# A change to a kernel

A Trainium2 kernel in Tile for eight cores. Each change is traced through the code before it is run; then its result is given, and at the end why.

## The inputs

From the reference program:

~~~python
D_MODEL = 2048
BATCH = 1
SEQ = 256
DEPTH = 1
CTX_LEN = 256
GRID_W = 64
N_BRANCH = 4
BRANCH_W = D_MODEL // N_BRANCH
GROUP_W = 128
N_GROUPS = BRANCH_W // GROUP_W
N_IN_SLICES = 8
IN_W = N_IN_SLICES * BRANCH_W
POOL_WINDOWS = (2, 4, 8, 16)
CHUNK = 128
CONV_W = 4
LRU_C = 8.0
NA_HEADS = N_GROUPS
NA_HEAD_DIM = GROUP_W
NA_WIN_R = 8
NA_WIN_C = 16
D_FF = -(-(8 * D_MODEL) // (3 * 256)) * 256
EPS = 1e-6
NEG_INF = -1e30
kernel_name = "hybrid_pool_sgu_rglru_natten_gated_merge"
_drawn_inputs = setup_float32
def setup_float32(seed: int = 0) -> dict:
    key = jax.random.key(0)
    ks = jax.random.split(key, 32)
    f32 = jnp.float32
    D = D_MODEL
    def nrm(k, shape, std):
        return jax.random.normal(k, shape, f32) * std
    a_c = jax.random.uniform(ks[21], (DEPTH, 2, BRANCH_W), f32, 0.9, 0.999)
    a_base = a_c ** (1.0 / LRU_C)
    return {
        "x": nrm(ks[0], (BATCH, SEQ, D), 1.0),
        "c": nrm(ks[1], (BATCH, D), 1.0),
        "ctx": nrm(ks[2], (BATCH, CTX_LEN, D), 1.0),
        "c_ctx": nrm(ks[3], (D,), 1.0),
        "w_mod": nrm(ks[4], (DEPTH, D, 6 * D), 0.5 * D ** -0.5),
        "b_mod": nrm(ks[5], (DEPTH, 6 * D), 0.02),
        "g_mix": 1.0 + nrm(ks[6], (DEPTH, D), 0.02),
        "g_ffn": 1.0 + nrm(ks[7], (DEPTH, D), 0.02),
        "g_final": 1.0 + nrm(ks[8], (D,), 0.02),
        "w_in": nrm(ks[9], (DEPTH, D, IN_W), D ** -0.5),
        "w_pool": nrm(ks[10], (DEPTH, N_GROUPS, GROUP_W, GROUP_W), GROUP_W ** -0.5),
        "pool_scale": 1.0 + nrm(ks[11], (DEPTH, BRANCH_W), 0.1),
        "gmlp_ln_g": 1.0 + nrm(ks[12], (DEPTH, BRANCH_W), 0.02),
        "w_sp": nrm(ks[13], (DEPTH, N_GROUPS, CHUNK, CHUNK), CHUNK ** -0.5),
        "b_sp": 1.0 + nrm(ks[14], (DEPTH, N_GROUPS, CHUNK), 0.1),
        "conv_w": nrm(ks[15], (DEPTH, CONV_W, BRANCH_W), CONV_W ** -0.5),
        "conv_b": nrm(ks[16], (DEPTH, BRANCH_W), 0.02),
        "w_rg": nrm(ks[17], (DEPTH, 2, N_GROUPS, GROUP_W, GROUP_W), GROUP_W ** -0.5),
        "b_rg": nrm(ks[18], (DEPTH, 2, BRANCH_W), 0.1),
        "w_ig": nrm(ks[19], (DEPTH, 2, N_GROUPS, GROUP_W, GROUP_W), GROUP_W ** -0.5),
        "b_ig": nrm(ks[20], (DEPTH, 2, BRANCH_W), 0.1),
        "lru_lam": jnp.log(a_base) - jnp.log1p(-a_base),
        "rpb": nrm(ks[22], (DEPTH, NA_HEADS, 2 * NA_WIN_R - 1, 2 * NA_WIN_C - 1), 0.1),
        "w_branch": nrm(ks[23], (DEPTH, N_BRANCH, BRANCH_W, D), BRANCH_W ** -0.5),
        "w_gate": nrm(ks[24], (DEPTH, D, N_BRANCH, D), D ** -0.5),
        "w_out": nrm(ks[25], (DEPTH, D, D), D ** -0.5),
        "w_ffn_gate": nrm(ks[26], (DEPTH, D, D_FF), D ** -0.5),
        "w_ffn_up": nrm(ks[27], (DEPTH, D, D_FF), D ** -0.5),
        "w_ffn_down": nrm(ks[28], (DEPTH, D_FF, D), D_FF ** -0.5),
    }
def setup_float32(seed=0):
    import zlib
    import numpy as np
    out = dict(_drawn_inputs(seed))
    spreads = {}
    factors = {'g_mix': 5.79,
     'g_ffn': 33.597,
     'g_final': 23.021,
     'pool_scale': 14.576,
     'gmlp_ln_g': 67.16,
     'b_sp': 14.015,
     'b_rg': 23.971,
     'b_ig': 20.673,
     'rpb': 200.0,
     'conv_b': 10.387}
    for name, (base, spread) in spreads.items():
        noise = np.random.default_rng([zlib.crc32(name.encode()), seed]).standard_normal(out[name].shape)
        drawn = base * np.exp(spread * noise) if base else spread * noise
        out[name] = __import__('jax').numpy.asarray(drawn.astype(out[name].dtype))
    for name, factor in factors.items():
        out[name] = (out[name] * factor).astype(out[name].dtype)
    return out
def setup_inputs():
    return {k: jnp.asarray(v).astype(jnp.bfloat16) for k, v in setup_float32(0).items()}
~~~

## The kernel

This version passes the check below. Parts that the changes do not touch are left out, as marked.

~~~python
from contextlib import ExitStack
from concourse import mybir
import concourse.bass as bass
AF = mybir.ActivationFunctionType
OP = mybir.AluOpType
BF = mybir.dt.bfloat16
F32 = mybir.dt.float32
ET = mybir.EngineType
AX = ("core_a", "core_b", "hbm")
GX = ("core_a", "core_b")
G8 = [list(range(8))]
EPS = 1e-6
NEG = -1e30
FB = 704
def input_shard_spec():
    return {
        "ctx": (None, AX, None),
        "w_gate": (None, None, None, AX),
        "w_branch": (None, None, None, AX),
        "w_out": (None, None, AX),
        "w_ffn_gate": (None, None, AX),
        "w_ffn_up": (None, None, AX),
# ... lines 23 to 37 left out
def kernel(tc, ins, outs):
    nc = tc.nc
    V, S, PE, PL, SP = nc.vector, nc.scalar, nc.tensor, nc.gpsimd, nc.sync
    es = ExitStack()
    with es:
# ... lines 43 to 46 left out
        def bank(dt=F32):
            return psp.tile([128, 512] if dt == F32 else [128, 1024], dt, name="ps", tag="ps")
        hx = keep.tile([128, 8, 516], BF, name="hx")
        cx = keep.tile([128, 8, 512], BF, name="cx")
        m1g = keep.tile([128, 8, 4, 2], F32, name="m1g")
        m2g = keep.tile([128, 8, 4], F32, name="m2g")
        stg = keep.tile([128, 8, 4], F32, name="stg")
        ag = [keep.tile([128, 8, 6 + h, 128], BF, name=f"ag{h}") for h in range(2)]
# ... lines 55 to 61 left out
        incs = {}
        def send(i, dst, src, a2a=False):
            pat = "R p S f -> S p R f" if a2a else "R p f -> S p R f"
            if len(dst.shape) == 4:
                dst = dst.rearrange("p r a b -> p r (a b)")
            kw = {"rearrange": pat} if a2a else {"repeat": pat}
            incs[i] = (cc.remote_dma_broadcast_einops(dst, src, remote_sem=cc.sems[i], **kw), dst)
        def wait(i):
            inc, dst = incs[i]
            cc.wait_inc(cc.sems[i], inc, acquire=[dst])
# ... lines 72 to 75 left out
        xcn = ring.tile([128, 2, 2048], BF, name="rg", tag="rg")
        xc, xn = xcn[0:64, 0, :], xcn[0:64, 1, :]
        S.dma_start(out=xcn[32:64, 0, :], in_=ins["ctx"][0])
        vr1 = keep.tile([48, 128], BF, name="vr1")
        S.dma_start(out=vr1[0:16, :], in_=rows(ins["c"][0]))
        S.dma_start(out=vr1[16:32, :], in_=rows(ins["c_ctx"][:]))
        S.dma_start(out=vr1[32:48, :], in_=rows(ins["g_mix"][0]))
        ident = keep.tile([128, 128], BF, name="ident")
# ... lines 84 to 86 left out
        epst = keep.tile([128, 1], F32, name="epst")
        V.memset(epst[:], EPS)
        ones = keep.tile([128, 128], BF, name="ones")
        V.memset(ones[:], 1.0)
        tab = keep.tile([128, 3, 8], F32, name="tab")
# ... lines 92 to 96 left out
        cv = keep.tile([128, 3, 1], F32, name="cv")
        V.tensor_copy(cv[:], tab[:, :, bass.ds(pv, 1)])
        hw, hh, fl = cv[:, 0, :], cv[:, 1, :], cv[:, 2, :]
        vr2 = keep.tile([26, 128], BF, name="vr2")
        vr4 = keep.tile([8, 128], BF, name="vr4")
        vr3 = keep.tile([4, 128], BF, name="vr3")
        VC1 = keep.tile([128, 48], F32, name="VC1")
        VC2 = keep.tile([128, 38], F32, name="VC2")
        tiny = keep.tile([128, 2], F32, name="tiny")
        scr = keep.tile([1, 128], BF, name="scr")
        with tc.manual_schedule(engines={ET.PE, ET.SP, ET.Pool, ET.DVE, ET.Activation}):
            nthr = [0]
            def hold(ap):
                i = nthr[0]
                nthr[0] += 1
                SP.dma_start(out=scr[0:1, i * 2:i * 2 + 2], in_=ap[0:1, 0:2])
            hist = []
            def load(out, in_, probe, depth=3):
                if len(hist) >= depth and len(hist) % 2 == 0:
                    hold(hist[-depth])
                SP.dma_start(out=out, in_=in_)
                hist.append(probe)
            wgd = ins["w_gate"][0].rearrange("(k p) n c -> p k n c", p=128)
            gw = [ring.tile([128, 16, 256], BF, name="rg", tag="rg")]
# ... lines 121 to 125 left out
            for i in range(2):
                w = ring.tile([128, 8, 512], BF, name="rg", tag="rg")
# ... lines 128 to 134 left out
            T = st(1) * 1536 + st(2) * 512 + st(4) * 1536 + st(5) * 512 - st(7) * 1024
# ... lines 136 to 142 left out
            ss = keep.tile([64, 4], F32, name="ss")
            CUT = 1152
            S.activation(xn[:, 0:CUT], xc[:, 0:CUT], AF.Square, accum_out=ss[:, 0:1])
            V.tensor_tensor_reduce(xn[:, CUT:2048], xc[:, CUT:2048], xc[:, CUT:2048], 1.0, 0.0, OP.mult, OP.add, ss[:, 1:2])
            V.tensor_tensor(ss[:, 2:3], ss[:, 0:1], ss[:, 1:2], op=OP.add)
            S.activation(ss[:, 3:4], ss[:, 2:3], AF.Sqrt, scale=1.0 / 2048, bias=epst[0:64, :])
            V.reciprocal(ss[:, 3:4], ss[:, 3:4])
            for q in range(2):
                V.tensor_scalar(xn[:, q * 1024:q * 1024 + 1024], xc[:, q * 1024:q * 1024 + 1024], ss[:, 3:4], None, op0=OP.mult)
            pst = bank(BF)
            PE.transpose(pst[:, 0:48], vr1[:, :], ident[0:48, 0:48])
            V.tensor_copy(VC1[:], pst[:, 0:48])
            th32 = p1.tile([128, 32], F32, name="th32")
            S.activation(th32[:], VC1[:, 0:32], AF.Tanh, scale=0.5)
            pb = bank(BF)
            for k in range(16):
                PE.transpose(pb[:, k * 64:k * 64 + 64], xn[:, k * 128:k * 128 + 128], ident[0:64, 0:64])
            pbv = pb[:].rearrange("p (k s t) -> p k s t", k=16, s=2)
            xs = p1.tile([128, 16, 32], BF, name="xs", tag="sel")
            cs_ = p1.tile([128, 16, 32], BF, name="cs_", tag="cs")
            V.tensor_copy(xs[:], pbv[:, :, 0, :])
            send(0, hx[:, :, 0:512], xs[:].rearrange("p a b -> p (a b)"))
            sc = keep.tile([128, 2, 16], BF, name="sc")
            V.scalar_tensor_tensor(sc[:].rearrange("p a b -> p (a b)"), th32[:], 1.0, VC1[:, 0:32], op0=OP.add, op1=OP.mult)
            S.activation(tiny[:, 1:2], epst[:], AF.Sqrt)
            hold(xs[0:1, 0, 0:16])
            wf = p1.tile([128, 16, 2, FB], BF, name="wf")
            win_d = ins["w_in"][0].rearrange("(k p) c -> p k c", p=128)
            winw = wf[:].rearrange("p k u c -> p (k u c)")[:, 0:8192].rearrange("p (k c) -> p k c", k=16)
            def load_win(k0, k1):
                for c, off in ((0, offP), (256, offQ)):
                    SP.dma_start(out=winw[:, k0:k1, c:c + 256], in_=win_d[:, k0:k1, bass.ds(off, 256)])
            load_win(0, 4)
            m1 = p1.tile([128, 4, 2], F32, name="m1")
            negI = p1.tile([128, 128], BF, name="negI")
# ... lines 178 to 181 left out
            D = p1.tile([128, 2, 128], F32, name="D", tag="D")
            PL.iota(D[:], pattern=[[128, 2], [-1, 128]], base=0, channel_multiplier=1,
                    allow_small_or_imprecise_dtypes=True)
            tt = p1.tile([128, 128], F32, name="tt", tag="tt")
            PL.iota(tt[:], pattern=[[1, 128]], base=0, channel_multiplier=0, allow_small_or_imprecise_dtypes=True)
            zc = p1.tile([128, 2, 260], BF, name="zc", tag="zc")
# ... lines 188 to 199 left out
            V.scalar_tensor_tensor(m1[:], pm[:, 0:8].rearrange("p (a b) -> p a b", b=2), 0.5,
                                   VC2[:, 34:38].unsqueeze(2).broadcast_to([128, 4, 2]), op0=OP.mult, op1=OP.add)
            send(1, m1g[:].rearrange("p r a b -> p r (a b)"), m1[:].rearrange("p a b -> p (a b)"))
            hold(m1[:].rearrange("p a b -> p (a b)").bitcast(BF))
            load_win(4, 8)
            load_win(8, 12)
            load_win(12, 16)
            xo = p1.tile([128, 2, 256], BF, name="xo", tag="lsum")
            SP.dma_start(out=xo[:], in_=ins["x"][0].rearrange("(t p) d -> p t d", p=128)[:, :, bass.ds(pd * 256, 256)])
            wpool = p1.tile([128, 128], BF, name="wpool")
            wsp = p1.tile([128, 128], BF, name="wsp")
            wrg = p1.tile([128, 128], BF, name="wrg")
            wig = p1.tile([128, 128], BF, name="wig")
            bspb = p1.tile([128, 128], BF, name="bspb")
            biasT = p1.tile([128, 4, 64], BF, name="biasT")
            def load256(view):
                w = ring.tile([128, 16, 256], BF, name="rg", tag="rg")
                for q in range(2):
                    load(w[:, q * 8:q * 8 + 8, :], view[:, q * 8:q * 8 + 8, :], w[0:1, q * 8, 0:16])
                return w
# ... lines 220 to 224 left out
            hT = p1.tile([128, 16, 256], BF, name="hT", tag="hT")
            cT = p1.tile([128, 16, 256], BF, name="cT", tag="cT")
            A1 = p1.tile([128, 2, 16], F32, name="A1")
# ... lines 228 to 230 left out
            def modulate(s, ks):
                src, dst = ((hx, hT), (cx, cT))[s]
                for k in ks:
                    o_ = dst[:, k, :].rearrange("p (r t) -> p r t", r=8)
                    i_ = src[:, :, k * 32:k * 32 + 32]
                    bias = m1g[:, k // 4, k % 4, s:s + 1]
                    if k % 3 == 2 and (s == 0 or k > 8):
                        S.activation(o_, i_, AF.Identity, scale=A1[:, s, k:k + 1], bias=bias)
                    else:
                        V.tensor_scalar(o_, i_, A1[:, s, k:k + 1], bias, op0=OP.mult, op1=OP.add)
            modulate(0, range(16))
            S.copy(cs_[:], pbv[:, :, 1, :])
            send(2, cx[:], cs_[:].rearrange("p a b -> p (a b)"))
            wait(2)
            hold(cs_[0:1, 0, 0:16])
# ... lines 246 to 252 left out
            hoff = p1.tile([128, 3], F32, name="hoff")
# ... lines 254 to 258 left out
            cnt = p1.tile([128, 128], F32, name="cnt", tag="cnt")
            rcn = p1.tile([128, 128], F32, name="rcn", tag="rcn")
            lo = p1.tile([128, 128], F32, name="lo", tag="lo")
# ... lines 262 to 265 left out
            bm = p1.tile([128, 2, 128], F32, name="bm", tag="bm")
            band = p1.tile([128, 2, 128], BF, name="band")
            be = p1.tile([128, 2, 128], F32, name="be", tag="be")
            V.tensor_scalar(bm[:], D[:], hoff[:, 1:2], None, op0=OP.is_ge)
            V.scalar_tensor_tensor(bm[:], D[:], hw, bm[:], op0=OP.is_lt, op1=OP.mult)
            V.scalar_tensor_tensor(be[:], D[:], 0.0, cnt[:].unsqueeze(1).broadcast_to([128, 2, 128]), op0=OP.is_equal, op1=OP.mult)
            V.tensor_tensor(band[:], bm[:], be[:], op=OP.subtract)
            dg = p1.tile([128, 4, 128], BF, name="dg", tag="dg")
            for i in range(4):
                V.tensor_scalar(dg[:, i, :], ident[:], VC2[:, 24 + i:25 + i], None, op0=OP.mult)
            lk = p1.tile([128, 3], F32, name="lk")
            S.activation(lk[:, 0:1], VC2[:, 31:32], AF.Softplus, scale=-1.0)
            V.tensor_scalar(lk[:, 0:1], lk[:, 0:1], -4.0, None, op0=OP.mult)
            V.tensor_scalar(lk[:, 1:3], VC2[:, 29:31], 0.5, None, op0=OP.mult)
# ... lines 280 to 286 left out
            sx = p1.tile([128, 2, 2, 2, 2, 128], BF, name="sx", tag="b4")
# ... lines 288 to 294 left out
            V.tensor_copy(sxv[:, :, 1], sxv[:, :, 0])
            send(3, rx, sx[:].rearrange("p a b h t c -> p (a b h) (t c)"), a2a=True)
            hold(sx[0:1, 1, 1, 1, 1, 0:16])
            gw.append(load256(wgd[:, :, 1, :]))
            gw.append(ring.tile([128, 16, 256], BF, name="rg", tag="rg"))
# ... lines 300 to 306 left out
            st6 = p1.tile([128, 2, 6], F32, name="st6")
            mv = p1.tile([128, 2, 2], F32, name="mv")
# ... lines 309 to 312 left out
            V.reciprocal(mv[:, :, 1], mv[:, :, 1])
            send(15, stg[:], mv[:].rearrange("p a b -> p (a b)"))
            for rr in range(2):
                bt = biasT[rr * 64:rr * 64 + 64]
# ... lines 317 to 320 left out
            gth = keep.tile([128, 4, 2, 256], BF, name="gth")
            gstate = [0, None]
            def fill(m):
                for _ in range(m):
                    i = gstate[0]
                    if i == 128:
                        return
                    n, cb, k = i // 32, i // 16 % 2, i % 16
                    if k == 0:
                        gstate[1] = bank()
                    PE.matmul(gstate[1][:, 0:256], gw[n][:, k, cb * 128:cb * 128 + 128], hT[:, k, :], start=k == 0, stop=k == 15)
                    if k == 15:
                        S.activation(gth[:, n, cb, :], gstate[1][:, 0:256], AF.Tanh, scale=0.5)
                    gstate[0] += 1
            wait(3)
# ... lines 336 to 343 left out
            sel = p1.tile([128, 3, 2, 128], BF, name="sel", tag="sel")
            hv = p1.tile([128, 3, 128], BF, name="hv")
            uq = p1.tile([128, 256], BF, name="uq", tag="uq")
            cs = p1.tile([128, 3, 2, 128], BF, name="cs", tag="cs")
            stl = p1.tile([128, 2], F32, name="stl")
            sq = p1.tile([128, 2, 2, 2, 2, 128], BF, name="sq", tag="c4")
# ... lines 350 to 352 left out
            V.tensor_copy(sq[:, 1].rearrange("p g h t c -> p (g h t c)"), sq[:, 0].rearrange("p g h t c -> p (g h t c)"))
            send(5, rc, sq[:].rearrange("p x g h t c -> p (x g h) (t c)"), a2a=True)
            V.tensor_copy(sel[:].rearrange("p k t c -> p k (t c)"), rx[:, bass.ds(g3, 3), :])
            wait(5)
# ... lines 357 to 362 left out
            ssw = [ring.tile([128, 8, 512], BF, name="rg", tag="rg") for _ in range(2)]
            def load_ss(k0, k1):
                w = ssw[k0 // 8][:, k0 % 8:k0 % 8 + k1 - k0, :]
                load(w, wmod[:, k0:k1, bass.ds(pd * 512 + 6144, 512)], w[0:1, 0, 0:16])
# ... lines 367 to 374 left out
            kT = p1.tile([128, 512], BF, name="kT", tag="kT")
            qT = p1.tile([128, 128], BF, name="qT")
            zv = p1.tile([128, 512], BF, name="zv", tag="zv")
            wspT = p1.tile([128, 128], BF, name="wspT")
            uT = p1.tile([128, 128], BF, name="uT")
            gl = p1.tile([128, 256], BF, name="gl", tag="gl")
            glh = p1.tile([128, 2, 256], BF, name="glh")
            lg = p1.tile([128, 256], BF, name="lg", tag="lg")
            gq = p1.tile([128, 256], F32, name="gq")
            nmx = p1.tile([128, 3], F32, name="nmx")
            pr = p1.tile([128, 512], BF, name="pr", tag="pr")
            prT = p1.tile([128, 4, 128], BF, name="prT", tag="prT")
            ys = p1.tile([128, 640], BF, name="ys", tag="ys")
            sg = p1.tile([128, 128], F32, name="sg", tag="tt")
            po = p1.tile([128, 128], BF, name="po")
            lrA = p1.tile([128, 4, 512], F32, name="lrA", tag="cT")
            lrB = p1.tile([128, 4, 512], F32, name="lrB", tag="lrB")
            thr, thi, t2, aa = (lrA[:, i, :] for i in range(4))
            av, sqt, hf, hbk = (lrB[:, i, :] for i in range(4))
            X, C = slice(256, 512), slice(0, 256)
            def conv(s, w):
                for i in range(4):
                    PE.matmul(pz[:, w], dg[:, i, :], zc[:, s, i:i + 256], start=i == 0, stop=i == 3)
                S.activation(zv[:, w], pz[:, w], AF.Identity, bias=VC2[:, 28:29])
            def lru_gates(w):
                PE.matmul(pR[:, w], wrg[:], zv[:, w], start=True, stop=True)
                PE.matmul(pI[:, w], wig[:], zv[:, w], start=True, stop=True)
                S.activation(thr[:, w], pR[:, w], AF.Tanh, scale=0.5, bias=lk[:, 1:2])
                S.activation(av[:, w], thr[:, w], AF.Exp, scale=lk[:, 0:1], bias=lk[:, 0:1])
                S.activation(t2[:, w], thr[:, w], AF.Tanh, scale=lk[:, 0:1], bias=lk[:, 0:1])
                S.activation(thi[:, w], pI[:, w], AF.Tanh, scale=0.5, bias=lk[:, 2:3])
            def lru_v(w):
                V.tensor_tensor(aa[:, w], av[:, w], av[:, w], op=OP.mult)
                V.scalar_tensor_tensor(aa[:, w], aa[:, w], 1.0, t2[:, w], op0=OP.add, op1=OP.mult)
# ... lines 409 to 451 left out
            V.scalar_tensor_tensor(thi[:, X], thi[:, X], 1.0, zv[:, X], op0=OP.add, op1=OP.mult)
            V.tensor_reduce(nmx[:, 0:1], pS[:], axis=mybir.AxisListType.X, op=OP.max, negate=True)
            lru_gates(C)
            V.tensor_scalar(gq[:], gq[:], 0.044715, 1.0, op0=OP.mult, op1=OP.add)
            V.tensor_tensor(gq[:], gq[:], lg[:], op=OP.mult)
            lru_v(C)
            S.activation(pr[:], pS[:], AF.Exp, bias=nmx[:, 0:1], accum_out=nmx[:, 1:2])
            S.activation(gq[:], gq[:], AF.Tanh, scale=0.7978845608028654)
            V.scalar_tensor_tensor(thi[:, C], thi[:, C], 1.0, zv[:, C], op0=OP.add, op1=OP.mult)
            for w in (C, X):
                S.activation(sqt[:, w], aa[:, w], AF.Sqrt, scale=-1.0)
            V.reciprocal(nmx[:, 2:3], nmx[:, 1:2])
            V.tensor_scalar(pr[:], pr[:], nmx[:, 2:3], None, op0=OP.mult)
# ... lines 465 to 476 left out
            S.copy(prT[:].rearrange("p a b -> p (a b)"), pP[:, 0:512])
            S.activation(ys[:, 256:384], pY[:, 128:256], AF.Copy, scale=VC2[:, 32:33])
            V.scalar_tensor_tensor(thi[:, C], thi[:, C], 0.5, sqt[:, C], op0=OP.mult, op1=OP.mult)
            V.tensor_tensor_scan(hbk[:, 0:256][:, ::-1], av[:, 0:256][:, ::-1], thi[:, 0:256][:, ::-1], 0.0, op0=OP.mult, op1=OP.add)
# ... lines 481 to 490 left out
            V.tensor_tensor(ys[:, 384:640], hf[:, X], hbk[:, X], op=OP.add)
            send(4, yg, ys[:])
            fgd = ins["w_ffn_gate"][0].rearrange("(k p) c -> p k c", p=128)
            fud = ins["w_ffn_up"][0].rearrange("(k p) c -> p k c", p=128)
            wfl = [((0, 256), u, k0, k1) for u, k0, k1 in ((0, 0, 4), (0, 4, 8), (1, 0, 8), (0, 8, 16), (1, 8, 16))]
            wfl += [((256, 704), u, q * 8, q * 8 + 8) for q in range(2) for u in range(2)]
            def load_wf(n, free=True):
                for _ in range(n):
                    (c0, c1), u, k0, k1 = wfl.pop(0)
                    o_, i_ = wf[:, k0:k1, u, c0:c1], (fgd, fud)[u][:, k0:k1, c0:c1]
                    if free:
                        SP.dma_start(out=o_, in_=i_)
                    else:
                        load(o_, i_, wf[0:1, k0, u, c0:c0 + 16])
# ... lines 505 to 507 left out
            wo = ring.tile([128, 16, 256], BF, name="rg", tag="rg")
            def load_wo(k0, k1):
                load(wo[:, k0:k1, :], ins["w_out"][0].rearrange("(k p) c -> p k c", p=128)[:, k0:k1, :], wo[0:1, k0, 0:16])
            load_wo(0, 8)
            fill(128)
            xoT = keep.tile([128, 2, 256], BF, name="xoT")
# ... lines 514 to 518 left out
            lsum = p1.tile([128, 4, 256], BF, name="lsum", tag="lsum")
            ygv = yg.rearrange("p (g d) f -> p g d f", d=2)
            gfb = keep.tile([128, 256], BF, name="gfb")
            SP.dma_start(out=gfb[:], in_=ins["g_final"][bass.ds(pd * 256, 256)].partition_broadcast(128))
            def merge(h):
                prod = p1.tile([128, 2, 2, 2, 128], F32, name="prod", tag="b4")
                md = p1.tile([128, 2, 128], BF, name="md", tag=f"md{h}")
# ... lines 526 to 539 left out
                V.tensor_tensor(md[:], prod[:, 0, 0], prod[:, 1, 0], op=OP.add)
                send(6 + h, mgg[h], md[:].rearrange("p a b -> p (a b)"))
                hold(md[0:1, 0, 0:16])
                if h == 0:
# ... lines 544 to 547 left out
            def mod2(ks):
                for k in ks:
                    for j in range(4):
                        PE.matmul(pm2[:, j:j + 1], ssw[k // 8][:, k % 8, j * 128:j * 128 + 128], sc[:, 0, k:k + 1],
                                  start=k == 0 and j == 0, stop=k == 15 and j == 3)
# ... lines 553 to 559 left out
            merge(1)
            mod2(range(15, 16))
            m2 = p1.tile([128, 4], F32, name="m2")
            V.scalar_tensor_tensor(m2[:], pm2[:, 0:4], 0.5, VC2[:, 16:20], op0=OP.mult, op1=OP.add)
            send(8, m2g[:], m2[:])
            pm1b = bank()
            for j in range(2):
                for k in range(16):
                    PE.matmul(pm1b[:, j:j + 1], g1w[:, k, j * 128:j * 128 + 128], sc[:, 0, k:k + 1], start=k == 0, stop=k == 15)
            gt1 = p1.tile([128, 2], F32, name="gt1")
            V.scalar_tensor_tensor(gt1[:], pm1b[:, 0:2], 0.5, VC2[:, 20:22], op0=OP.mult, op1=OP.add)
            V.tensor_scalar(gt1[:], gt1[:], 0.5, None, op0=OP.mult)
            wm = bank()
            for _ in range(8):
                PE.matmul(wm[:], ident[:], wb[:, 0:2, :].rearrange("p a b -> p (a b)"), start=True, stop=True)
            xm = [p1.tile([128, 2, 128], BF, name=f"xm{h}") for h in range(2)]
            def outproj(h):
                pq = bank()
                for q in range(2):
                    for cb in range(2):
                        for kb in range(q * 8, q * 8 + 8):
                            PE.matmul(pq[:, cb * 128:cb * 128 + 128], wo[:, kb, cb * 128:cb * 128 + 128],
                                      mgg[h][:, kb // 2, kb % 2, :], start=kb == 0 and cb == 0, stop=kb == 15 and cb == 1)
                for cb in range(2):
                    V.scalar_tensor_tensor(xm[h][:, cb, :], pq[:, cb * 128:cb * 128 + 128], gt1[:, cb:cb + 1],
                                           xoT[:, cb, h * 128:h * 128 + 128], op0=OP.mult, op1=OP.add)
                send(9 + h, xg[h], xm[h][:].rearrange("p a b -> p (a b)"))
                hold(xm[h][0:1, 1, 0:16])
                load_wf(1)
            wait(6)
            wait(7)
            outproj(0)
            outproj(1)
            for i in (8, 9, 10):
                wait(i)
            m2f = m2g[:].rearrange("p a b -> p (a b)")
            A2 = p1.tile([128, 16], F32, name="A2")
            V.scalar_tensor_tensor(A2[:], m2f[:, 16:32], 1.0, VC2[:, 0:16], op0=OP.add, op1=OP.mult)
            load_wf(5, False)
            wdt = [ring.tile([128, 16, 256], BF, name="rg", tag="rg") for _ in range(3)]
            g2w = ring.tile([128, 16, 256], BF, name="rg", tag="rg")
            wd5 = p1.tile([128, 4, 256], BF, name="wd5")
            fdd = ins["w_ffn_down"][0].rearrange("(r f) c -> r f c", f=FB)
            def load_g2(q):
                load(g2w[:, q * 8:q * 8 + 8, :], wmod[:, q * 8:q * 8 + 8, bass.ds(pd * 256 + 10240, 256)], g2w[0:1, q * 8, 0:16], 4)
            for r in range(8):
                i, o = divmod(r, 3)
                if r >= 6:
                    load_g2(r - 6)
                load(wdt[i][:, o * 5:o * 5 + 5, :], fdd[r, 0:640, :].rearrange("(j p) c -> p j c", p=128), wdt[i][0:1, o * 5, 0:16], 4)
            for e in range(2):
                SP.dma_start(out=wd5[e * 64:e * 64 + 64], in_=fdd[:, 640:704, :].rearrange("(r e) p c -> p r e c", e=2)[:, :, e, :])
            wft = p1.tile([128, 16, 2, 64], BF, name="wft", tag="hT")
            bgu = p1.tile([128, 12], F32, name="bgu")
            act = [p1.tile([128, 6, 128], BF, name=f"act{h}", tag=("lsum", "ys")[h]) for h in range(2)]
            xA = [p1.tile([128, 16, 130], BF, name=f"xA{h}", tag=t) for h, t in ((0, "lrB"), (1, "cT"))]
            rB = [p1.tile([128, 128], F32, name=f"rB{h}", tag=("tt", "cnt")[h]) for h in range(2)]
            sqr = [None, None]
            def ffn_in(h):
                V.tensor_copy(xA[h][:, :, 128:129], m2f[:, 0:16].unsqueeze(2))
                for k in range(16):
                    V.tensor_scalar(xA[h][:, k, 0:128], xg[h][:, k // 2, k % 2, :], A2[:, k:k + 1], None, op0=OP.mult)
                sqr[h] = p1.tile([128, 8, 256], BF, name="sqr", tag=("c4", "b4")[h])
                S.activation(sqr[h][:], xg[h].rearrange("p r a b -> p r (a b)"), AF.Square)
                PL.tensor_tensor(sqr[h][:, 0:4], sqr[h][:, 0:4], sqr[h][:, 4:8], op=OP.add)
            pjk = {}
            def ffn_pair(j0, h, kh):
                if kh == 0:
                    for j in (j0, j0 + 1):
                        pjk[h, j] = bank()
                for u in range(2):
                    for k in range(kh * 8, kh * 8 + 8):
                        for j in (j0, j0 + 1):
                            PE.matmul(pjk[h, j][:, u * 256:u * 256 + 129], wf[:, k, u, j * 128:j * 128 + 128], xA[h][:, k, 0:129],
                                      start=k == 0 and u == 0, stop=k == 15 and u == 1)
            def ffn_four(h, kh):
                if kh == 0:
                    pjk[h, 4] = bank()
                for u in range(2):
                    for k in range(kh * 8, kh * 8 + 8):
                        PE.matmul(pjk[h, 4][:, u * 256:u * 256 + 129], wf[:, k, u, 512:640], xA[h][:, k, 0:129],
                                  start=k == 0 and u == 0, stop=k == 15 and u == 1)
            def row_scale(g):
                pr2 = bank()
                for k in range(8):
                    PE.matmul(pr2[:, 0:128], ones[:], sqr[g][:, k // 2, k % 2 * 128:k % 2 * 128 + 128], start=k == 0, stop=k == 7)
                S.activation(rB[g][:], pr2[:, 0:128], AF.Sqrt, scale=1.0 / 2048, bias=epst[:])
                V.reciprocal(rB[g][:], rB[g][:])
            def ffn_up(h, js):
                for j in js:
                    pp = pjk[h, j] if j < 5 else bank()
                    if j == 4:
                        ffn_four(h, 1)
                    if j == 5:
                        for k in range(16):
                            PE.matmul(pp[:, 0:129], wft[:, k].rearrange("p u c -> p (u c)"), xA[h][:, k, 0:129],
                                      start=k == 0, stop=k == 15)
                    t1 = p1.tile([128, 2, 128], F32, name="t1", tag=("D", "bm")[j % 2])
                    s1 = p1.tile([128, 128], F32, name="s1", tag=("rcn", "lo")[j % 2])
                    if j < 5:
                        ppv = pp[:].rearrange("p (u t) -> p u t", u=2)
                        if h == 0:
                            V.tensor_copy(bgu[:, 2 * j:2 * j + 2], ppv[:, :, 128])
                        V.tensor_tensor(t1[:], ppv[:, :, 0:128], rB[h][:].unsqueeze(1).broadcast_to([128, 2, 128]), op=OP.mult)
                        S.activation(s1[:], t1[:, 0], AF.Silu, bias=bgu[:, 2 * j:2 * j + 1])
                        V.scalar_tensor_tensor(act[h][:, j, :], t1[:, 1], bgu[:, 2 * j + 1:2 * j + 2], s1[:], op0=OP.add, op1=OP.mult)
                    else:
                        for u in range(2):
                            ps_ = slice(u * 64, u * 64 + 64)
                            if h == 0:
                                V.tensor_copy(bgu[0:64, 10 + u:11 + u], pp[ps_, 128:129])
                            V.tensor_tensor(t1[0:64, u], pp[ps_, 0:128], rB[h][ps_], op=OP.mult)
                        S.activation(s1[0:64], t1[0:64, 0], AF.Silu, bias=bgu[0:64, 10:11])
                        V.scalar_tensor_tensor(s1[0:64], t1[0:64, 1], bgu[0:64, 11:12], s1[0:64], op0=OP.add, op1=OP.mult)
                        V.tensor_scalar(act[h][0:64, 5, :], s1[0:64], hoff[0:64, 2:3], None, op0=OP.mult)
                        V.tensor_scalar(act[h][64:128, 5, :], s1[0:64], hh[0:64], None, op0=OP.mult)
            gate = p1.tile([1, 2, 2], BF, name="gate")
            xmt, gtb = [], p1.tile([128, 256], F32, name="gtb", tag="zc")
            def residual_rows(h):
                pt = bank(BF)
                for cb in range(2):
                    PE.transpose(pt[:, cb * 128:cb * 128 + 128], xm[h][:, cb, :], ident[:])
                t = p1.tile([128, 256], BF, name="xmt", tag=("gl", "lg")[h])
                S.copy(t[:], pt[:, 0:256])
                xmt.append(t)
            ffn_in(0)
            ffn_in(1)
            ffn_pair(0, 0, 0)
            ffn_pair(0, 1, 0)
            row_scale(0)
            def send_act(i, h, q):
                send(i, ag[h][:, :, q * 2:q * 2 + 2, :], act[h][:, q * 2:q * 2 + 2, :].rearrange("p a b -> p (a b)"))
                wait(i)
            def gt2_mm(pm3, ks):
                for k in ks:
                    for j in range(2):
                        PE.matmul(pm3[:, j:j + 1], g2w[:, k, j * 128:j * 128 + 128], sc[:, 0, k:k + 1],
                                  start=k == 0 and j == 0, stop=k == 15 and j == 1)
            def gt2_rows(pm3):
                g2c = p1.tile([128, 2], F32, name="g2c")
                gt2 = p1.tile([128, 2, 128], BF, name="gt2")
                V.scalar_tensor_tensor(g2c[:], pm3[:, 0:2], 0.5, VC2[:, 22:24], op0=OP.mult, op1=OP.add)
                V.tensor_copy(gt2[:], g2c[:].unsqueeze(2).broadcast_to([128, 2, 128]))
                return gt2
            for q in range(3):
                if q == 1:
                    ffn_pair(2, 0, 0)
                    ffn_pair(2, 1, 0)
                    for h in range(2):
                        ffn_four(h, 0)
                for h in range(2):
                    if q < 2:
                        ffn_pair(q * 2, h, 1)
                    if q == 0 and h == 0:
                        row_scale(1)
                    if q == 2 and h == 1:
                        for j in (4, 5):
                            ffn_up(h, (j,))
                            if j == 4:
                                PL.tensor_copy(gate[:], g2w[0:1, 8:16:4, 0:2])
                            send({4: 19, 5: 21}[j], ag[h][:, :, j, :], act[h][:, j, :])
                            wait({4: 19, 5: 21}[j])
                    else:
                        ffn_up(h, range(q * 2, q * 2 + 2))
                        send_act((11, 12, 16, 17, 18)[q * 2 + h], h, q)
                    if q == 0 and h == 1:
                        for u in range(2):
                            PL.tensor_copy(wft[:, :, u, :], wf[:, :, u, 640:704])
            residual_rows(0)
            residual_rows(1)
            S.activation(tiny[:, 0:1], epst[:], AF.Sqrt)
            ob = ring.tile([128, 2, 8, 256], BF, name="rg", tag="rg")
            so = [p1.tile([128, 2, 130], BF, name=f"so{h}") for h in range(2)]
            sm = [p1.tile([128, 4], F32, name=f"sm{h}") for h in range(2)]
            tls = [None, None]
            def down_a(h, cs, o_, rs, jp):
                for r, j in [(r, j) for r in rs for j in (2 * jp, 2 * jp + 1)]:
                    PE.matmul(o_, ag[h][:, r, j, :], wdt[r // 3][:, r % 3 * 5 + j, cs], start=r == 0 and j == 0, stop=False)
            def down_4(h, cs, o_, rs=range(8)):
                for r in rs:
                    PE.matmul(o_, ag[h][:, r, 4, :], wdt[r // 3][:, r % 3 * 5 + 4, cs], start=False, stop=False)
            def down_5(h, cs, o_):
                if h == 0:
                    for r in range(4):
                        PE.matmul(o_, tls[h][:, r, :], wd5[:, r, cs], start=False, stop=r == 3)
                else:
                    for r in range(8):
                        PE.matmul(o_, ag[h][:, r, 5, :], wd5[:, r // 2, cs], start=False, stop=r == 7)
            def tail_sum(h):
                tls[h] = p1.tile([128, 4, 128], BF, name="tl", tag=("pr", "prT")[h])
                agv = ag[h][:, :, 0:6, :].rearrange("p (r e) j t -> p r e j t", e=2)
                V.tensor_tensor(tls[h][:], agv[:, :, 0, 5, :], agv[:, :, 1, 5, :], op=OP.add)
            xn_ = [p1.tile([128, 256], F32, name="xn2", tag=("zv", "kT")[h]) for h in range(2)]
            jk_ = [p1.tile([128, 256], F32, name="jk", tag=("be", "dg")[h]) for h in range(2)]
            fos = [[fo0[:, :, c * 130:c * 130 + 130] for c in range(2)], fo]
            def finish_rows(h, c, po_, i):
                cs = slice(c * 128, c * 128 + 128)
                xn, jk = xn_[h][:, cs], jk_[h][:, cs]
                V.tensor_tensor(xn, po_, gtb[:, cs], op=OP.mult)
                V.tensor_tensor(xn, xn, xmt[h][:, cs], op=OP.add)
                S.activation(jk, xn, AF.Square, accum_out=sm[h][:, 2 + c:3 + c])
                V.tensor_tensor(so[h][:, c, 0:128], xn, gfb[:, cs], op=OP.mult)
                S.activation(so[h][:, c, 128:130], sm[h][:, 2 + c:3 + c].broadcast_to([128, 2]), AF.Copy, scale=0.5)
                send(i, fos[h][c], so[h][:, c, :])
                wait(i)
            def scale(h):
                parts = fos[h]
                for c in range(2):
                    V.tensor_reduce(sm[h][:, c:c + 1], parts[c][:, :, 128:130], axis=mybir.AxisListType.XY, op=OP.add)
                    if c == 0:
                        V.tensor_scalar(sm[h][:, 0:1], sm[h][:, 0:1], 1.0 / 2048, EPS, op0=OP.mult, op1=OP.add)
                S.activation(sm[h][:, 1:2], sm[h][:, 1:2], AF.Sqrt, scale=1.0 / 2048, bias=sm[h][:, 0:1])
                V.reciprocal(sm[h][:, 1:2], sm[h][:, 1:2])
                obv = ob[:, h].rearrange("p r (c f) -> p r c f", c=2)
                for q in range(2):
                    rs_ = slice(q * 4, q * 4 + 4)
                    V.tensor_scalar(obv[:, rs_, 0, :], parts[0][:, rs_, 0:128], sm[h][:, 1:2], None, op0=OP.mult)
                    if q == 0:
                        V.tensor_scalar(obv[:, rs_, 1, :], parts[1][:, rs_, 0:128], sm[h][:, 1:2], None, op0=OP.mult)
                    else:
                        S.activation(obv[:, rs_, 1, :], parts[1][:, rs_, 0:128], AF.Copy, scale=sm[h][:, 1:2])
                    SP.dma_start(out=outs[0][0, h * 128:h * 128 + 128, q * 1024:q * 1024 + 1024], in_=ob[:, h, rs_, :].rearrange("p a b -> p (a b)"))
            C0, C1 = slice(0, 128), slice(128, 256)
            pds = [[bank()[:, 0:128] for _ in range(2)] for _ in range(2)]
            def down_all(rs):
                for jp in range(2):
                    for h in range(2):
                        for c, w in enumerate((C0, C1)):
                            down_a(h, w, pds[h][c], rs, jp)
            down_all(range(5))
            down_all(range(5, 6))
            pm3 = bank()
            gt2_mm(pm3, range(8))
            down_all(range(6, 7))
            gt2_mm(pm3, range(8, 16))
            gt2 = gt2_rows(pm3)
            tail_sum(0)
            for c, w in enumerate((C0, C1)):
                down_4(0, w, pds[0][c], range(7))
            pgt = bank()
            for cb in range(2):
                PE.matmul(pgt[:, cb * 128:cb * 128 + 128], gt2[:, cb, :], ident[:], start=True, stop=True)
            S.copy(gtb[:], pgt[:, 0:256])
            down_all(range(7, 8))
            for c, w in enumerate((C0, C1)):
                down_4(0, w, pds[0][c], range(7, 8))
            for h in range(2):
                if h == 1:
                    for c, w in enumerate((C0, C1)):
                        down_4(1, w, pds[1][c])
                for c, w in enumerate((C0, C1)):
                    down_5(h, w, pds[h][c])
                    finish_rows(h, c, pds[h][c], ((13, 22), (14, 20))[h][c])
            hold(so[1][0:1, 1, 128:130])
            scale(0)
            scale(1)
~~~

## The check

Each version is built for the chip and then run in the instruction-level simulator with its race detector on. The run must end, and the outputs must be finite and agree with the reference within bounds. A version can fail by a data race, a semaphore race, a deadlock, NaN or inf, wrong values, a read of memory that it has not written, or a refusal by the build. The simulator fills memory that was never written with NaN and refuses most reads of bytes that still belong to an earlier tile. Tile gives a tile its slot at its first write; tiles of one tag take their slots in the order in which the code first writes them, while other ready work may be reordered; a deadlock over slots is found when the kernel is built.

## Change 1, to the kernel above

~~~diff
--- before.py
+++ after.py
@@ -757,15 +757,14 @@
                 xn, jk = xn_[h][:, cs], jk_[h][:, cs]
                 V.tensor_tensor(xn, po_, gtb[:, cs], op=OP.mult)
                 V.tensor_tensor(xn, xn, xmt[h][:, cs], op=OP.add)
-                S.activation(jk, xn, AF.Square, accum_out=sm[h][:, 2 + c:3 + c])
+                S.activation(jk, xn, AF.Square, accum_out=so[h][:, c, 128:130].bitcast(F32))
                 V.tensor_tensor(so[h][:, c, 0:128], xn, gfb[:, cs], op=OP.mult)
-                S.activation(so[h][:, c, 128:130], sm[h][:, 2 + c:3 + c].broadcast_to([128, 2]), AF.Copy, scale=0.5)
                 send(i, fos[h][c], so[h][:, c, :])
                 wait(i)
             def scale(h):
                 parts = fos[h]
                 for c in range(2):
-                    V.tensor_reduce(sm[h][:, c:c + 1], parts[c][:, :, 128:130], axis=mybir.AxisListType.XY, op=OP.add)
+                    V.tensor_reduce(sm[h][:, c:c + 1], parts[c][:, :, 128:130].bitcast(F32), axis=mybir.AxisListType.XY, op=OP.add)
                     if c == 0:
                         V.tensor_scalar(sm[h][:, 0:1], sm[h][:, 0:1], 1.0 / 2048, EPS, op0=OP.mult, op1=OP.add)
                 S.activation(sm[h][:, 1:2], sm[h][:, 1:2], AF.Sqrt, scale=1.0 / 2048, bias=sm[h][:, 0:1])
~~~

### Trace

1. The diff, in order.
   - Hunk line 1, `finish_rows`: the Square activation's `accum_out` moves from `sm[h][:, 2 + c:3 + c]` (F32, one column) to `so[h][:, c, 128:130].bitcast(F32)`, two bf16 columns seen as one F32.
   - Hunk line 2: the Copy activation that wrote `so[h][:, c, 128:130]` with two bf16 halves of the sum is removed.
   - Hunk line 3, `scale`: the `tensor_reduce` input becomes `parts[c][:, :, 128:130].bitcast(F32)`.
   - No tag, bank, semaphore index or send count changes.

2. Shape and alignment of the new output. `so` is `p1.tile([128, 2, 130], BF)`, so a row is 260 elements, 520 bytes. For c=0 the column starts at element 128, byte 256; for c=1 at element 130+128=258, byte 516. Both are multiples of 4. The Trainium skill, "SBUF", asks that an operand start at a multiple of its element size; 256 and 516 satisfy it provided the tile base does, and pool slots are padded well above 4 bytes. The slice `so[h][:, c, 128:130]` is [128, 2] with unit last step, so the bitcast gives [128, 1] F32, the shape `sm[h][:, 2 + c:3 + c]` had. A bitcast of a sliced BF/F32 view already appears in the other direction in `hold(m1[:]...bitcast(BF))`; here the last dimension shrinks 2 to 1 and the partition step of 260 bf16 becomes 130 F32, a whole number. Legal.

3. Shape and alignment of the new input. `fos = [[fo0[:, :, c * 130:c * 130 + 130] for c in range(2)], fo]`. For h=0, `fo0` has a last extent covering at least 260; `parts[c][:, :, 128:130]` is [128, 8, 2]. If the row per r is 260 elements, offsets are r*260+128 and r*260+258, all even; the F32 step is 130. For h=1, if `fo[c]` has rows of 130 elements, the offset is r*130+128, step 65 F32. Even in each case. The declarations of `fo0` and `fo` stand in left-out lines 55 to 61, so their base and exact row are unseen; the send of a 130-wide payload into each fixes only 130 elements per r for `fo`, not its row. An odd base or an odd row in a bf16 buffer would break it, and nothing printed suggests one.

4. Does bitcast accept a non-contiguous view with last extent 2 and shape [128, 8, 2]? The last dimension is contiguous and even, outer steps even. The conversion is exact. The result is [128, 8, 1], and `axis=XY` reduces 8 and 1 to a [128, 1] output, as before with 8 and 2.

5. Values. Before, each core sent two bf16 copies of 0.5 times its sum, and the reduction over 8 cores and 2 copies gave the total of 8 sums. Now each core sends one F32 sum, and the reduction over 8 by 1 gives the same total. The factor 0.5 and the doubling vanish together. c=0 then scales by 1/2048 and adds EPS; c=1 feeds `AF.Sqrt, scale=1.0 / 2048, bias=sm[h][:, 0:1]`. Unchanged and more exact.

6. Does the transfer keep F32 bits? The send source is `so[h][:, c, :]`, bf16, into bf16 `fos[h][c]`: same dtype, so a copy of bytes. Could the F32's low half look like a bf16 NaN and be reported? A low half with exponent bits all ones is a possible pattern, near 1 in 256 per value. A DMA computes nothing, and the reads use the F32 view. `hold(so[1][0:1, 1, 128:130])` copies the two halves of one value as bytes into `scr`, BF to BF. A finite check on bf16 views during copies is not described.

7. Order. Who writes so's 130 columns before the send? `V.tensor_tensor(so[h][:, c, 0:128], ...)` writes 0:128 and the Square writes 128:130 through the accumulator. Bytes disjoint, and both are read by the send; the dependency goes through the tile's bitcast view. The removed Copy carried an ACT wait only on its own engine; the accumulator write now carries the ACT-to-send edge itself. The Trainium skill, "VectorE: DVE Perf Modes", notes that an accumulator output read by the next op needs a semaphore; Tile supplies it, since accum_out is a tracked write, as with `ss[:, 0:1]`, read by DVE. The final `hold` reads so[1] after it on SP with the same tracking.

8. `sm` afterwards: columns 2 and 3 are no longer written or read; columns 0 and 1 are written by the reduces before use. Does `sm`'s first write move? It shifts to `scale`; its name is its own tag, one slot per tile, so no slot wait arises.
   `so`'s first write is now the Square, on an own tag too.

9. Low-precision check: `accum_out` is F32 by its view, and the reduce input and output are F32. That is no worse than the bf16 input before.

10. Weighing. The riskiest access is the F32 read of `parts[c][:, :, 128:130]`; the even offsets 128 and 258 and the even steps close it, leaving only the unseen base and row. The forecast is a pass.

Verdict before the run: it passes the check (chance of passing: 85 in 100).

### Result

The version produced NaN or inf.

~~~text
concourse.bass_interp.WorkerFailure: Worker process crashed during simulation: 1 (exit code 1), 3 (exit code 1), 4 (exit code 1), 5 (exit code 1), 6 (exit code 1), 7 (exit code 1)
Worker 1 raised bass_rust.NonfiniteError: so1_1697 has 1 nan elements, 0.006009615384615385%
(The other workers' errors are in this exception's `raised`, and on stderr.)
~~~

## Why change 1 failed

Another version passed the same check. Against the failing version:

~~~diff
--- before.py
+++ after.py
@@ -759,7 +759,7 @@
                 V.tensor_tensor(xn, xn, xmt[h][:, cs], op=OP.add)
                 S.activation(jk, xn, AF.Square, accum_out=so[h][:, c, 128:130].bitcast(F32))
                 V.tensor_tensor(so[h][:, c, 0:128], xn, gfb[:, cs], op=OP.mult)
-                send(i, fos[h][c], so[h][:, c, :])
+                send(i, fos[h][c].bitcast(F32), so[h][:, c, :].bitcast(F32))
                 wait(i)
             def scale(h):
                 parts = fos[h]
~~~

The changed `accum_out=so[h][:, c, 128:130].bitcast(F32)` puts one F32 sum in two bf16 columns. The high half of a finite F32 is a finite bf16, but the low half, which comes first in memory (column 128), holds arbitrary mantissa bits. It reads as a bf16 NaN when its eight exponent bits are all ones and its fraction is not zero, nearly 1 in 256. `send(i, fos[h][c], so[h][:, c, :])` still reads the slice as bf16.

The message says so1 has 1 NaN element, 0.006009615384615385%. That is 1 in 16640 = 128 × 130, the size of one `so[1][:, c, :]`. The message names no instruction, but that send is the only access to `so[1]` of that size in the code, and the repair changes that line alone. With 128 low halves per send, about 0.5 such elements are expected in each send, and each of the eight cores makes four.

The deciding rule follows from the message's element count and the repair: the simulator tests elements by the dtype of the reading view.

The repair's `send(i, fos[h][c].bitcast(F32), so[h][:, c, :].bitcast(F32))` views the same 260 bytes as 65 F32 words, so the sum is tested whole. It moves the same bytes and removes the complaint; the numbers were not wrong.

On a chip only the checker objects: the DMA page counts a cast where source and destination dtypes differ, here both are bf16, and a plain transfer copies bytes.

The trace in hindsight. Step 6 went wrong. It found the fault, "a possible pattern, near 1 in 256 per value", then closed it with "A finite check on bf16 views during copies is not described". That treats the absence of a description as a guarantee. The check fails a version for NaN on the way, and the send is a read of `so` in bf16.

The count was also left at one value. Each send carries 128 low halves; with `h` in two, `c` in two and eight cores, 32 sends carry 4096, so about 16 bad patterns are expected, making a hit nearly certain.

Printed code gave the contrast: `m1` is an F32 tile and is sent as F32, while `so` is BF and the send line was not retyped.

Step 6's other reader, `hold(so[1][0:1, 1, 128:130])`, still reads two bf16 halves in the passing version. It covers one value per core, and the passing run met no bad pattern there. Step 10 carried the error on: it called the F32 read of `parts[c][:, :, 128:130]` the riskiest access and left only the unseen base and row open, when the bf16 send of step 6 was the open risk. The alignment and shape of steps 2 to 5 and the arithmetic of steps 2 and 5 stand up.

To carry over. When F32 values are packed into a bf16 tile through a bitcast, check the dtype of every later view, transfers included. A low half read as bf16 can be a NaN to the simulator, so multiply the 1 in 256 by the number of values sent.
